# A change to a kernel

A Trainium2 kernel in Tile for eight cores. Each change is traced through the code before it is run; then its result is given, and at the end why.

## The inputs

From the reference program:

~~~python
D_MODEL = 2048
BATCH = 1
SEQ = 256
DEPTH = 2
HEAD_DIM = 128
N_A = DEPTH // 2
N_B = DEPTH - N_A
N_HEADS_A = 12
N_KV_A = 2
HPG_A = N_HEADS_A // N_KV_A
CMP_LEN = 32
CMP_STRIDE = 16
CMP_HIDDEN = 256
SLC_BLK = 64
N_SEL = 16
WIN_A = 512
Q_BLK_A = 64
DIL_CONFIGS = ((128, 1), (512, 4), (2048, 16))
N_DIL_GROUPS = len(DIL_CONFIGS)
DIL_HEADS = 4
N_KV_B = DIL_HEADS
Q_BLK_B = 128
N_MEM = 256
N_MEM_HEADS = 4
D_FF = -(-(8 * D_MODEL) // (3 * 256)) * 256
ROPE_THETA = 10000.0
EPS = 1e-6
NEG_INF = -1e30
TINY = 1e-30
A_Q = N_HEADS_A * HEAD_DIM
A_KV = 6 * N_KV_A * HEAD_DIM
A_GATE = 3 * N_HEADS_A
MEM_Q = N_MEM_HEADS * HEAD_DIM
A_IN = A_Q + A_KV + A_GATE + MEM_Q
A_OUT_IN = A_Q + MEM_Q
B_Q = N_DIL_GROUPS * DIL_HEADS * HEAD_DIM
B_IN = B_Q + MEM_Q
B_OUT_IN = DIL_HEADS * HEAD_DIM + MEM_Q
kernel_name = "yoco_nsa_dilated_mem_swiglu"
~~~

The reference program's inputs, by name, type and shape, before any split over the cores:

~~~text
x: bfloat16 [1, 256, 2048]
mem: bfloat16 [1, 256, 2048]
a_norm_attn: bfloat16 [1, 2048]
a_w_in: bfloat16 [1, 2048, 3620]
a_gate_bias: bfloat16 [1, 36]
a_cmp_pe_k: bfloat16 [1, 32, 128]
a_cmp_w1_k: bfloat16 [1, 4096, 256]
a_cmp_w2_k: bfloat16 [1, 256, 128]
a_cmp_pe_v: bfloat16 [1, 32, 128]
a_cmp_w1_v: bfloat16 [1, 4096, 256]
a_cmp_w2_v: bfloat16 [1, 256, 128]
a_norm_mem: bfloat16 [1, 2048]
a_w_mem_kv: bfloat16 [1, 2048, 1024]
a_w_out: bfloat16 [1, 2048, 2048]
a_norm_ffn: bfloat16 [1, 2048]
a_w_gate: bfloat16 [1, 2048, 5632]
a_w_up: bfloat16 [1, 2048, 5632]
a_w_down: bfloat16 [1, 5632, 2048]
kv_norm: bfloat16 [2048]
w_kv_shared: bfloat16 [2048, 1024]
b_norm_attn: bfloat16 [1, 2048]
b_w_in: bfloat16 [1, 2048, 2048]
b_norm_mem: bfloat16 [1, 2048]
b_w_mem_kv: bfloat16 [1, 2048, 1024]
b_w_out: bfloat16 [1, 1024, 2048]
b_norm_ffn: bfloat16 [1, 2048]
b_w_gate: bfloat16 [1, 2048, 5632]
b_w_up: bfloat16 [1, 2048, 5632]
b_w_down: bfloat16 [1, 5632, 2048]
final_norm: bfloat16 [2048]
~~~

## The kernel

This version passes the check below. Parts that the changes do not touch are left out, as marked.

~~~python
import numpy as np
import ml_dtypes
import concourse.bass as bass
from concourse import mybir
S8 = ("core_a", "core_b", "hbm")
BF = mybir.dt.bfloat16
H = mybir.dt.float16
HS = 1.0 / 16
F32 = mybir.dt.float32
ACT = mybir.ActivationFunctionType
OP = mybir.AluOpType
X = mybir.AxisListType.X
G8 = [list(range(8))]
D = 2048
KT = 16
T = 128
# ... lines 17 to 44 left out
MA0, MA1, MC0, MC1, MB0, MB1, MEND = 0, 128, 384, 391, 406, 406 + 384, 406 + 384 + 768
def _consts():
# ... lines 47 to 50 left out
    masks = np.zeros((8, 128, MEND), np.float32)
    for c in range(8):
        for h in range(2):
# ... lines 54 to 58 left out
            masks[c, 0:96, (MA0, MA1)[h]:(MA0, MA1)[h] + n] = np.tile(causal, (6, 1))
            nb = (NB0, NB)[h]
            ends = np.arange(nb) * 16 + 31
            cm = np.where(ends[None, :] <= t[:, None], 0.0, NEG)
            masks[c, 0:96, (MC0, MC1)[h]:(MC0, MC1)[h] + nb] = np.tile(cm, (6, 1))
            dist = t[:, None] - keys[None, :]
            for g, (w, r) in enumerate(((128, 1), (512, 4), (2048, 16))):
                ok = (dist >= 0) & (dist <= w) & (dist % r == 0)
                m = np.where(ok, 0.0, NEG)
                off = (MB0, MB1)[h] + g * n
                for hh in range(4):
                    masks[c, 32 * hh:32 * hh + 16, off:off + n] = m
# ... lines 71 to 76 left out
    hm = np.zeros((96, 6), np.float32)
    for i in range(96):
        hm[i, i // 16] = 1.0
    bf = ml_dtypes.bfloat16
    return (np.ascontiguousarray(cs.reshape(128, 512)).astype(np.float32), masks.astype(bf), flags,
            hm, np.eye(128, dtype=np.float32).astype(bf))
def kernel(tc, ins, outs):
    nc = tc.nc
    out = outs[0]
    V, A, P, PE = nc.vector, nc.scalar, nc.gpsimd, nc.tensor
    cs_np, mk_np, fl_np, hm_np, id_np = _consts()
    cs_d = nc.inline_tensor(cs_np, name="c_cs")
    mk_d = nc.inline_tensor(mk_np, name="c_masks")
    fl_d = nc.inline_tensor(fl_np, name="c_flags")
    hm_d = nc.inline_tensor(hm_np, name="c_hm")
    id_d = nc.inline_tensor(id_np, name="c_id")
    sp = nc.sync.partition_id()
    vp = nc.vector.partition_id()
    with tc.sbuf_pool(name="sb", bufs=1) as sb, tc.sbuf_pool(name="wk", bufs=2) as wk, \
            tc.psum_pool(name="ps", bufs=1) as ps, tc.manual_schedule():
        SY = mybir.DependencyInfo(mybir.DependencyClass.Sync, mybir.DependencyReason.DATA)
        chain = []
        def ld(o, i):
# ... lines 100 to 106 stand in the diff
            chain.append(d)
            return d
        def bank(name, dt=F32):
            return ps.tile([128, 512 if dt == F32 else 1024], dt, name=name, tag="b", bufs=8)
        early2 = sb.tile([128, 2 * KT * FF], BF, name="early2", tag="wgu")
        xin = [early2[:, D * h:D * h + D] for h in range(2)]
        ident = sb.tile([128, 128], BF, name="ident")
        gsrc0 = sb.tile([16, 128], BF, name="gsrc0")
        gsrc = sb.tile([86, 128], BF, name="gsrc")
        cs = sb.tile([128, 2, 256], F32, name="cs")
        fl = sb.tile([128, 6], F32, name="fl")
        gnames = ("a_norm_attn", "a_norm_mem", "kv_norm", "b_norm_attn", "b_norm_mem", "a_norm_ffn", "b_norm_ffn", "final_norm")
        def ld_gain(i):
            n = gnames[i]
            v = ins[n] if n in ("kv_norm", "final_norm") else ins[n][0]
            o = 16 * i if i < 5 else 80 + 2 * (i - 5)
            ld(gsrc[o:o + (16 if i < 5 else 2), :], v.rearrange("(k p) -> k p", p=128))
        ld(xin[0], ins["x"][0, 0:128, :])
        lds(ident[:], id_d[:, :])
        lds(gsrc0[:], ins["a_norm_attn"][0].rearrange("(k p) -> k p", p=128))
        ld(xin[1], ins["x"][0, 128:256, :])
        win = ins["a_w_in"][0].rearrange("(k p) c -> p k c", p=128)
        wkt = sb.tile([128, KT, 128], BF, name="wkt")
        ok_ = sp * 128 + ((sp + 2) // 8) * 256 + 1536
        ld(wkt[:], win[:, :, bass.ds(ok_, 128)])
        wv = sb.tile([128, KT, 64], BF, name="wv")
        ov = sp * 64 + (sp // 4) * 256 + 2304
        ld(wv[:], win[:, :, bass.ds(ov, 64)])
        ld(fl[:], fl_d[bass.ds(sp, 1)].rearrange("a p f -> p (a f)"))
        ld(cs[:].rearrange("p a t -> p (a t)"), cs_d[:, :])
        wq = sb.tile([128, KT, 256], BF, name="wq")
        oq = sp * 256 + ((sp + 2) // 8) * 1572
        ld(wq[:], win[:, :, bass.ds(oq, 256)])
# ... lines 140 to 146 stand in the diff
        for i in range(4):
            ld_gain(i)
        xo = wk.tile([128, 2, 256], BF, name="xo", tag="qc")
        ld(xo[:], ins["x"][0, :, bass.ds(sp * 256, 256)].rearrange("(t p) c -> p t c", p=128))
# ... lines 151 to 159 stand in the diff
        ld(hm[:], hm_d[:, :])
        masks = sb.tile([128, MEND], BF, name="masks")
        ld(masks[:, 0:MB0], mk_d[bass.ds(sp, 1)].rearrange("a p f -> p (a f)")[:, 0:MB0])
        for i, n in enumerate("kv"):
            ld(w2[:, i], ins[f"a_cmp_w2_{n}"][0].rearrange("(t p) c -> p t c", p=128))
        for i in range(4, 8):
# ... lines 166 to 172 stand in the diff
            src = ins[f"{l}_w_out"][0].rearrange("(k p) c -> p k c", p=128)
            for k in range(0, kt, 4):
                ldw(t[:, k:k + 4], src[:, k:k + 4])
            return t
        def new_gu(l):
            t = sb.tile([128, 2 * KT * FF], BF, name=f"wgu{l}", tag="wgu")
            return t[:].rearrange("p (k c) -> p k c", k=KT)
        def load_gu(l, t, k0, k1):
            gs = ins[f"{l}_w_gate"][0].rearrange("(k p) c -> p k c", p=128)
            us = ins[f"{l}_w_up"][0].rearrange("(k p) c -> p k c", p=128)
            for k in range(k0, k1, 2):
                ldw(t[:, k:k + 2, 0:FF], gs[:, k:k + 2])
                ldw(t[:, k:k + 2, FF:2 * FF], us[:, k:k + 2])
        def load_dn(l):
            wdt = sb.tile([128, 6, D], BF, name=f"wdown{l}", tag="wdown")
            ds_ = ins[f"{l}_w_down"][0]
            for k in range(5):
                for j in range(2):
                    ldw(wdt[:, k, 1024 * j:1024 * j + 1024], ds_[128 * k:128 * k + 128, 1024 * j:1024 * j + 1024])
            ldw(wdt[0:64, 5, :], ds_[640:704, :])
# ... lines 193 to 198 left out
        load_gu("a", wgua, 4, KT)
        identh = sb.tile([128, 128], H, name="identh")
        V.tensor_copy(identh[:], ident[:])
# ... lines 202 to 210 left out
        for h in range(2):
            V.tensor_copy(exp6[:, h].rearrange("p (a b) -> p a b", a=6), ident[0:32, 16 * h:16 * h + 16].unsqueeze(1).to_broadcast([32, 6, 16]))
        ones8 = onesf[0:8, :]
        def warm(n):
            p = bank("warm")
            for _ in range(n):
                PE.matmul(p[:, 0:512], lhsT=ident[:], rhs=ident[:].unsqueeze(1).to_broadcast([128, 4, 128]), start=True, stop=True)
# ... lines 218 to 222 left out
        def g_at_rows():
            tp = bank("tpg", BF)
# ... lines 225 to 227 left out
        def gain_rows():
            tp = bank("tpg", BF)
            PE.transpose(tp[:, 0:86], gsrc[:], ident[0:86, 0:86])
            V.tensor_copy(gains[:], tp[:, 0:86])
        _, g_mem, g_kv, g_b, g_memb = (gains[:, 16 * i:16 * i + 16] for i in range(5))
        g_ffa, g_ffb, g_fin = (gains[:, 80 + 2 * i:82 + 2 * i] for i in range(3))
        def rope_base(i, h):
            t = wk.tile([128, 2, 128], F32, name="rt", tag="rt", bufs=4)
            tok = slice(128 * h, 128 * h + 128)
            P.tensor_scalar(out=t[:, 0], in0=cs[:, 0, tok], scalar1=fl[:, 2 * i:2 * i + 1], scalar2=fl[:, 2 * i + 1:2 * i + 2],
                            op0=OP.mult, op1=OP.add)
            P.tensor_scalar(out=t[:, 1], in0=cs[:, 1, tok], scalar1=fl[:, 2 * i:2 * i + 1], scalar2=None, op0=OP.mult)
            return t
        def rope_scale(t, rb):
            V.tensor_tensor(out=t[:], in0=t[:], in1=rb.unsqueeze(1).to_broadcast([128, 2, 128]), op=OP.mult)
        def bcast_col(col, dst):
            dgf = wk.tile([128, 128], F32, name="dgf", tag="rb", bufs=1)
            V.tensor_scalar(out=dgf[:], in0=ident[:], scalar1=col, scalar2=None, op0=OP.mult)
            p = bank("rbp")
            PE.matmul(p[:, 0:128], lhsT=onesf[:], rhs=dgf[:], start=True, stop=True)
# ... lines 248 to 262 stand in the diff
                tpx = bank("tpx", BF).rearrange("p (k t) -> p k t", k=8)
                for k in range(8):
                    PE.transpose(tpx[:, k], xin[h][:, 128 * (8 * j + k):128 * (8 * j + k) + 128], ident[:])
                banks.append(tpx)
            if h == 0:
                g_at_rows()
# ... lines 269 to 275 stand in the diff
            for k in range(k0, k1):
                V.scalar_tensor_tensor(out=xlo[:, k, tok], in0=xb[h][0][k // 8][:, k % 8], scalar=g_at[:, k:k + 1], in1=xT[:, k, tok], op0=OP.mult, op1=OP.subtract)
        def prep_r1(h):
            ss = xb[h][1]
            rc_ = sb.tile([128, 1], F32, name=f"rxc{h}")
            V.tensor_scalar(out=ss[:, 1:2], in0=ss[:, 0:1], scalar1=1.0 / D, scalar2=EPS, op0=OP.mult, op1=OP.add)
            P.tensor_tensor(out=rc_[:], in0=ss[:, 1:2], in1=mhalf[:], op=OP.pow)
            rxc[h] = rc_
        def prep_r2(h):
            rb_ = wk.tile([128, 128], F32, name=f"rxb{h}", tag=f"r{h}", bufs=1)
# ... lines 286 to 289 left out
        def blend(pst, n, dst):
            tb = wk.tile([128, 256], H, name="blt", tag="blt", bufs=1)
            A.activation(out=tb[:, 0:n * 128], in_=pst, func=ACT.Copy)
            tq = bank("tpb", H)
            for i in range(n):
                PE.transpose(tq[:, 128 * i:128 * i + 128], tb[:, 128 * i:128 * i + 128], identh[:])
            V.tensor_scalar(out=dst, in0=tq[:, 0:n * 128], scalar1=fl[:, 5:6], scalar2=None, op0=OP.mult)
            V.scalar_tensor_tensor(out=dst, in0=tb[:, 0:n * 128], scalar=fl[:, 4:5], in1=dst, op0=OP.mult, op1=OP.add)
        def fold(t, g):
            for k in range(KT):
                A.activation(out=t[:, k].bitcast(H), in_=t[:, k], func=ACT.Copy, scale=g[:, k:k + 1])
                yield
        mshs = {}
        def mem_norm_a(h):
# ... lines 304 to 310 stand in the diff
        def mem_norm_b(h):
            sh = memin[h].bitcast(H)
            V.tensor_scalar(out=sh, in0=memin[h], scalar1=mshs[h][:, 1:2], scalar2=None, op0=OP.mult)
        def mem_norm_c(h):
            tok = slice(128 * h, 128 * h + 128)
            sh = memin[h].bitcast(H)
            for j in range(2):
# ... lines 318 to 328 stand in the diff
            b = wk.tile([128, 2, 128], F32, name="rb", tag="rb", bufs=1)
            p3 = pst.rearrange("p (i t) -> p i t", i=n)
            co, si = (tab[:, j].unsqueeze(1).to_broadcast([128, n, 128]) for j in range(2))
            V.tensor_tensor(out=b[0:64, 0:n], in0=p3[64:128], in1=si[64:128], op=OP.mult)
            V.tensor_tensor(out=b[64:128, 0:n], in0=p3[0:64], in1=si[0:64], op=OP.mult)
            V.tensor_tensor(out=a[:, 0:n], in0=p3, in1=co, op=OP.mult)
            return a, b
        def bcast(cc, sem, o, i, **kw):
            inc = cc.remote_dma_broadcast_einops(o, i, remote_sem=sem, **kw)
            cc.wait_inc(sem, inc, acquire=[o])
        class Stat:
            def __init__(self, ssall, name):
                self.ss, self.name = ssall, name
            def a(self):
                p = bank("str")
                PE.matmul(p[:, 0:1], lhsT=self.ss, rhs=ones8[:, 0:1], start=True, stop=True)
                rc = wk.tile([128, 2], F32, name="rcs", tag="rc")
                V.tensor_scalar(out=rc[:, 0:1], in0=p[:, 0:1], scalar1=HS * HS / D, scalar2=HS * HS * EPS, op0=OP.mult, op1=OP.add)
                P.tensor_tensor(out=rc[:, 1:2], in0=rc[:, 0:1], in1=mhalf[:], op=OP.pow)
                self.dgf = wk.tile([128, 128], F32, name="dgf", tag="rb", bufs=1)
                V.tensor_scalar(out=self.dgf[:], in0=ident[:], scalar1=rc[:, 1:2], scalar2=None, op0=OP.mult)
            def b(self):
                self.r = wk.tile([128, 128], F32, name=self.name, tag="r" + self.name[-1], bufs=1)
                p = bank("rbp")
# ... lines 353 to 356 left out
        def send_h(cc, sems, h, gain, dst, ssdst):
            hsrc = hT[h]
            hb = wk.tile([128, 2, T], H, name="hb", tag="hb", bufs=1)
            sqt = wk.tile([128, 2, T], BF, name="sqt", tag="sqt", bufs=1)
            if gain is None:
                V.tensor_scalar(out=hb[:], in0=hsrc[:], scalar1=HS, scalar2=None, op0=OP.mult)
            else:
                for f in range(2):
                    V.tensor_scalar(out=hb[:, f], in0=hsrc[:, f], scalar1=gain[:, f:f + 1], scalar2=HS, op0=OP.mult, op1=OP.mult)
            A.activation(out=sqt[:], in_=hsrc[:], func=ACT.Square)
            bcast(cc, sems[0], dst, hb[:], repeat="R p f t -> S p R f t")
            p = bank("sts")
# ... lines 369 to 380 left out
        def gu_gen(h, w, rhs, stat):
# ... lines 382 to 390 left out
            for pr, mts in enumerate(((5, 0, 6, 1, 7), (2, 8, 3, 9), (4, 10))):
# ... lines 392 to 404 left out
                th = wk.tile([128, 2, T], F32, name="th", tag="th", bufs=1)
                U, G, W = bk["U"], bk["G"], bk.get("W")
# ... lines 407 to 434 left out
        def dn_gen(cc, dn, sems, h, wdt):
            act = acts[h]
            for f in range(2):
                part = wk.tile([128, 8, T], H, name="part", tag="part")
                for s4 in range(2):
# ... lines 440 to 450 left out
                    else:
                        V.tensor_copy(o, p[:])
                        bcast(cc, sems[f], dn[f], part[:], rearrange="R p S t -> S p R t")
# ... lines 454 to 460 left out
        def mem_attn(qpads, kvm, osend, nh0):
# ... lines 462 to 473 left out
            dg = wk.tile([128, 128], H, name="dgm", tag="dgm")
# ... lines 475 to 488 left out
        ba = {}
# ... lines 490 to 495 left out
            ba["ss", h] = xtile("a", "ss", h, [8, T], F32)
            ba["hid", h] = xtile("a", "hid", h, [128, 8, 64])
        for f in range(2):
            ba["dn", 0, f] = xtile("a", f"dn{f}", 0, [128, 8, T])
        ba["h2", 0] = xtile("a", "h2", 0, [128, 8, 2, T])
        ba["ss2", 0] = xtile("a", "ss2", 0, [8, T], F32)
        ba["mem"] = sb.tile([128, 8, 256], H, name="mem_alla", tag="mem_all")
        def run(g):
            for _ in g:
                pass
        hsil = sb.tile([128, 2, 2, 2, NB], H, name="hsil")
        pe = sb.tile([128, 8], F32, name="pe")
        mss = [sb.tile([128, 256], H, name=f"ms{l}") for l in range(2)]
        gates = sb.tile([96, 2, 2, 3], F32, name="gates")
        with tc.collective(replica_groups=G8, shared_outs=[t[:] for t in ba.values()], sems=19) as cc:
# ... lines 511 to 515 left out
            prep_lo(0, 0, 16)
# ... lines 517 to 519 left out
            def kv_mm(h):
                tok = slice(128 * h, 128 * h + 128)
                p = bank("kvp")
                for i, xx in enumerate((xT, xlo)):
                    for k in range(KT):
                        PE.matmul(p[:, 0:128], lhsT=wkt[:, k], rhs=xx[:, k, tok], start=(k == 0 and i == 0), stop=(k == KT - 1 and i == 1))
                for k in range(KT):
                    PE.matmul(p[:, 128:192], lhsT=xT[:, k, tok], rhs=wv[:, k], start=(k == 0), stop=(k == KT - 1))
                pkv[h] = p
            def kv_ev(h):
                p = pkv[h]
                kvs = wk.tile([128, 2, 128], H, name="kvs", tag="kvs")
                vs = wk.tile([128, 64], H, name="vs", tag="vs")
                a, b = rope(p[:, 0:128], 1, rta[h][0])
                V.tensor_tensor(out=a[:, 0], in0=a[:, 0], in1=b[:, 0], op=OP.add)
                A.activation(out=kvs[:, 0], in_=a[:, 0], func=ACT.Copy)
                A.activation(out=vs[:], in_=p[:, 128:192], func=ACT.Copy, scale=rxc[h][:])
                V.tensor_tensor(out=kvs[:, 1], in0=a[:, 0], in1=kvs[:, 0], op=OP.subtract)
# ... lines 538 to 547 stand in the diff
            def q_ev(h):
                p = pqa[h]
                qs = wk.tile([128, 8, 2, 2, 16], H, name="qs", tag="qs")
                a, b = rope(p[:, 0:256], 2, rta[h][1])
                V.tensor_tensor(out=a[:], in0=a[:], in1=b[:], op=OP.add)
                a4 = a[:].rearrange("p i (s t) -> p i s t", s=8)
                qv = qs[:].rearrange("p s w i t -> p w i s t")
                A.activation(out=qv[:, 0], in_=a4, func=ACT.Copy)
                V.tensor_tensor(out=qv[:, 1], in0=a4, in1=qv[:, 0], op=OP.subtract)
                bcast(cc, next(sem), ba["q", h][:], qs[:].rearrange("p s w i t -> p s (w i) t"), rearrange="R p S i t -> S p R i t")
            def gate_mm():
                xq = wk.tile([128, KT, 32], H, name="xq", tag="xq", bufs=1)
                for h in range(2):
                    V.tensor_tensor(out=xq[:, :, 16 * h:16 * h + 16], in0=xT[:, :, bass.ds(vp * 16 + 128 * h, 16)],
                                    in1=rxb[h][:, bass.ds(vp * 16, 16)].unsqueeze(1).to_broadcast([128, KT, 16]), op=OP.mult)
                p = bank("gps")
                for k in range(KT):
                    PE.matmul(p[0:32, 0:36], lhsT=xq[:, k], rhs=wg[:, k], start=(k == 0), stop=False)
                PE.matmul(p[0:32, 0:36], lhsT=ones_r[0:1, 0:32], rhs=gb[:], start=False, stop=True)
                g16 = wk.tile([32, 36], F32, name="g16", tag="g16", bufs=1)
                V.tensor_copy(g16[:], p[0:32, 0:36])
                return g16
            def gate_ev(g16):
                p = bank("gps2")
                for h in range(2):
                    PE.matmul(p[0:96, 36 * h:36 * h + 36], lhsT=exp6[:, h], rhs=g16[:], start=True, stop=True)
                gm = wk.tile([96, 4, 6, 3], F32, name="gm", tag="gm", bufs=1)
                V.tensor_tensor(out=gm[:], in0=p[0:96, 0:72].rearrange("p (g h b) -> p g h b", g=4, h=6),
                                in1=hm[:].unsqueeze(1).unsqueeze(3).to_broadcast([96, 4, 6, 3]), op=OP.mult)
                gt = gates[:].rearrange("p h g b -> p (h g) b")
                V.reduce_sum(out=gt, in_=gm[:].rearrange("p g h b -> p g b h"), axis=X)
                A.activation(out=gt, in_=gt, func=ACT.Tanh, scale=0.5)
                V.tensor_scalar(out=gt, in0=gt, scalar1=1.0, scalar2=0.5, op0=OP.add, op1=OP.mult)
            def comp_hid(h):
                kv = ba["kv", h]
                nb, b0 = (7, 0) if h == 0 else (8, 7)
                V.tensor_tensor(out=ctile[:, :, 128 * h:128 * h + 128], in0=kv[:, 0:4, 0], in1=kv[:, 0:4, 1], op=OP.add)
                xs = wk.tile([128, 4, 4, 8], H, name="xs", tag="xs", bufs=1)
                for l in range(4):
                    V.tensor_tensor(out=xs[:, l, :, 0:nb].rearrange("p (a g) b -> p a g b", a=2),
                                    in0=ctile[:, :, bass.ds(vp * 4 + (l + 16 * b0), nb, step=16)].rearrange("p (a g) b -> p a g b", a=2),
                                    in1=pe[:, l:8:4].unsqueeze(2).unsqueeze(3).to_broadcast([128, 2, 2, nb]), op=OP.add)
                p = bank("hps")
                n2 = 2 * nb
                for kvi in range(2):
                    for ht in range(2):
                        o = (2 * kvi + ht) * 16
                        for l in range(4):
                            PE.matmul(p[:, o:o + n2], lhsT=w1[:, kvi, l, 128 * ht:128 * ht + 128],
                                      rhs=xs[:, l, 2 * kvi:2 * kvi + 2, 0:nb], start=(l == 0), stop=(l == 3))
                hs = wk.tile([128, 64], H, name="hs", tag="hs", bufs=1)
                if nb == 7:
                    V.memset(hs[:], 0.0)
                V.tensor_copy(hs[:].rearrange("p (a n) -> p a n", a=4)[:, :, 0:n2], p[:, 0:64].rearrange("p (a n) -> p a n", a=4)[:, :, 0:n2])
                bcast(cc, next(sem), ba["hid", h][:], hs[:], repeat="R p f -> S p R f")
            def attn_a(h):
                qa = ba["q", h]
# ... lines 605 to 611 left out
                nb, b0 = (7, 0) if h == 0 else (8, 7)
                nblk = NB0 if h == 0 else NB
                kvt = [ba["kv", i] for i in range(nk)]
# ... lines 615 to 618 left out
                for g in range(2):
                    sc = bank("sca")
                    PE.matmul(sc[0:96, 0:2 * n], lhsT=ident[0:96, 0:96], rhs=masks[0:96, moff:moff + n].unsqueeze(1).to_broadcast([96, 2, n]), start=True, stop=False)
                    for br in range(2):
                        for kt in range(nk):
                            o = br * n + kt * 128
                            for a_, b_ in ((0, 0), (0, 1), (1, 0)):
                                PE.matmul(sc[0:96, o:o + 128], lhsT=ql[g][a_], rhs=kvt[kt][:, 4 + 2 * br + g, b_], start=False, stop=(br == 1 and kt == nk - 1 and a_ == 1))
                    scs.append(sc)
                yield
# ... lines 629 to 644 stand in the diff
                        PE.matmul(p[:, 16 * g:16 * g + nblk], lhsT=w2[:, 0, ht], rhs=hsil[:, 0, ht, g, 0:nblk], start=(ht == 0), stop=(ht == 1))
                    for ht in range(2):
                        PE.matmul(p[0:nblk, 64 + 128 * g:192 + 128 * g], lhsT=hsil[:, 1, ht, g, 0:nblk], rhs=w2[:, 1, ht], start=(ht == 0), stop=(ht == 1))
                kc = wk.tile([128, 2, 16], H, name="kc", tag="kc")
                vc = wk.tile([16, 256], H, name="vc", tag="vc")
                V.tensor_scalar(out=kc[:, :, 0:nblk], in0=p[:, 0:32].rearrange("p (g b) -> p g b", g=2)[:, :, 0:nblk], scalar1=0.5, scalar2=None, op0=OP.mult)
                sc2 = bank("sc2")
                for g in range(2):
                    o = 16 * g
                    PE.matmul(sc2[0:96, o:o + nblk], lhsT=ident[0:96, 0:96], rhs=masks[0:96, coff:coff + nblk], start=True, stop=False)
                    for w in range(2):
                        PE.matmul(sc2[0:96, o:o + nblk], lhsT=ql[g][w], rhs=kc[:, g, 0:nblk], start=False, stop=(w == 1))
                V.tensor_scalar(out=vc[0:nblk, :], in0=p[0:nblk, 64:320], scalar1=0.5, scalar2=None, op0=OP.mult)
                yield
                V.reduce_max(out=mx[:, :, 0], in_=sc2[0:96, 0:32].rearrange("p (g b) -> p g b", g=2)[:, :, 0:nblk], axis=X)
                V.tensor_scalar(out=ng, in0=st[:, 0:6], scalar1=-1e20, scalar2=-SCALE, op0=OP.max, op1=OP.mult)
# ... lines 661 to 663 left out
                for g in range(2):
                    pr = prt[:, g]
                    for br in range(2):
                        A.activation(out=pr[:, br, 0:n], in_=scs[g][0:96, br * n:br * n + n], func=ACT.Exp, scale=SCALE, bias=ng[:, 3 * g + 1 + br:3 * g + 2 + br], accum_out=den[:, 3 * g + 1 + br:3 * g + 2 + br])
                    A.activation(out=pc[:, g, 0:nblk], in_=sc2[0:96, 16 * g:16 * g + nblk], func=ACT.Exp, scale=SCALE, bias=ng[:, 3 * g:3 * g + 1], accum_out=den[:, 3 * g:3 * g + 1])
                    prs.append(pr)
                yield
                V.tensor_scalar(out=den, in0=den, scalar1=TINY, scalar2=None, op0=OP.max)
                V.reciprocal(out=sca, in_=den)
                V.tensor_tensor(out=sca, in0=sca, in1=gates[:, h].rearrange("p g b -> p (g b)"), op=OP.mult)
                V.tensor_scalar(out=sca, in0=sca, scalar1=1.0, scalar2=None, op0=OP.min)
                dgs, pts = [], []
# ... lines 676 to 683 stand in the diff
                            i = br * nk + kt
                            PE.matmul(pt[:, 96 * i:96 * i + 96], lhsT=prs[g][:, br, 128 * kt:128 * kt + 128], rhs=dg[:, 1 + br], start=True, stop=True)
                    PE.matmul(pt2[0:nblk, 96 * g:96 * g + 96], lhsT=pc[:, g, 0:nblk], rhs=dg[:, 0], start=True, stop=True)
                    pq = wk.tile([128, 4, 96], H, name="pts", tag="pts")
                    A.activation(out=pq[:, 0:2 * nk].rearrange("p a b -> p (a b)"), in_=pt[:, 0:192 * nk], func=ACT.Copy)
                    pts.append(pq)
                yield
                pcs = wk.tile([16, 192], H, name="pcs", tag="pcs", bufs=1)
                V.tensor_copy(pcs[0:nblk], pt2[0:nblk, 0:192])
                po = bank("poa")
                for g in range(2):
                    og = po[:, 96 * g:96 * g + 96]
                    for br in range(2):
                        for kt in range(nk):
                            i = br * nk + kt
                            r0 = 2 * g + 4 * br
                            PE.matmul(og, lhsT=ba["v", kt][:, r0:r0 + 2].rearrange("p r f -> p (r f)"), rhs=pts[g][:, i], start=(i == 0), stop=False)
                    PE.matmul(og, lhsT=vc[0:nblk, 128 * g:128 * g + 128], rhs=pcs[0:nblk, 96 * g:96 * g + 96], start=False, stop=True)
                yield
                V.tensor_copy(os_[:, 0:12, :].rearrange("p a b -> p (a b)"), po[:, 0:192])
            osa = [sb.tile([128, 16, 16], H, name=f"osend{h}") for h in range(2)]
            def attn_a_mem(h):
                yield from mem_attn([qpad[h][:, 0], qpad[h][:, 1]], ba["mem"], osa[h], 12)
            def steps(g, n):
                for _ in range(n):
                    next(g)
            def weave(main, side, every):
                for i, _ in enumerate(main):
                    if i % every == every - 1:
# ... lines 713 to 753 stand in the diff
            next(m0)
            next(a1)
            next(m0)
            next(a0)
            next(m0)
            next(a0)
            next(a1)
# ... lines 761 to 774 stand in the diff
            out_proj(0, ba["o", 0], wouta, 16)
            send_h(cc, [next(sem), next(sem)], 0, g_ffa, ba["hg", 0][:], ba["ss", 0][:])
            next(m1)
            next(a1)
            run(a1)
            run(m1)
            bcast(cc, next(sem), ba["o", 1][:], osa[1][:], repeat="R p n t -> S p R n t")
            def fold_b():
                fk, fq = fold(wkvb, g_kv), fold(winb, g_b)
                while True:
                    n = [next(f, 0) for f in (fk, fq, fq)]
                    if 0 in n:
                        run(fk)
                        run(fq)
                        return
# ... lines 790 to 799 stand in the diff
            weave(dn_gen(cc, [t[:] for t in dna], [next(sem), next(sem)], 0, wdna), fb, 1)
            G = gu_gen(1, wgua, ba["hg", 1], sA[1])
            for _ in range(4):
                next(G)
                next(fb, None)
            dn_fin(dna, 0)
            send_h(cc, [next(sem), next(sem)], 0, None, ba["h2", 0][:], ba["ss2", 0][:])
            for _ in range(5):
                next(G)
                next(fb, None)
            run(fb)
        bb = {}
        for f in range(2):
            bb["dna", f] = xtile("a", f"dn{f}", 1, [128, 8, T])
        bb["h2a"] = xtile("a", "h2", 1, [128, 8, 2, T])
        bb["ss2a"] = xtile("a", "ss2", 1, [8, T], F32)
        bb["o"] = sb.tile([128, 2, 8, 8, 16], H, name="o_allb", tag="w1")
        for h in range(2):
            bb["q", h] = xtile("b", "q", h, [128, 8, 2, 16])
            bb["kv", h] = sb.tile([128, 8, 128], H, name=f"kv_allb{h}", tag=f"dn{h}_all0")
            bb["hg", h] = sb.tile([128, 8, 2, T], H, name=f"hg_allb{h}", tag=f"o_all{h}")
            bb["ss", h] = sb.tile([8, T], F32, name=f"ss_allb{h}", tag=f"ss_all{h}")
            bb["dn", h] = sb.tile([128, 2, 8, T], H, name=f"dn_allb{h}", tag=f"kv_all{h}")
            bb["h2", h] = sb.tile([128, 8, 2, T], H, name=f"h2_allb{h}", tag=("hg_all0", "h2_all0")[h])
            bb["ss2", h] = sb.tile([8, T], F32, name=f"ss2_allb{h}", tag=("ss2_all0", "ss2_b1")[h])
        bb["mem"] = sb.tile([128, 8, 256], H, name="mem_allb", tag="mem_all")
        sB = [Stat(ba["ss2", 0][:], "rB0"), Stat(bb["ss2a"][:], "rB1")]
        h2a = [ba["h2", 0], bb["h2a"]]
        pk, pq = {}, {}
        def mm_k(h):
            hin = h2a[h]
            pk[h] = bank("kvb")
            for k in range(KT):
                PE.matmul(pk[h][:, 0:128], lhsT=wkvb[:, k].bitcast(H), rhs=hin[:, k // 2, k % 2], start=(k == 0), stop=(k == KT - 1))
        def mm_q(h):
            hin = h2a[h]
            pq[h] = bank("qb")
            for i in range(2):
                for k in range(KT):
                    PE.matmul(pq[h][:, 128 * i:128 * i + 128], lhsT=winb[:, k, 128 * i:128 * i + 128].bitcast(H), rhs=hin[:, k // 2, k % 2], start=(k == 0), stop=(k == KT - 1))
# ... lines 840 to 855 left out
        def attn_b(h):
# ... lines 857 to 887 left out
            dg = wk.tile([128, 128], H, name="dgm", tag="dgm")
# ... lines 889 to 912 left out
        with tc.collective(replica_groups=G8, shared_outs=[t[:] for t in bb.values()], sems=23) as cc:
# ... lines 914 to 918 left out
            bcast(cc, next(sem), bb["mem"][:], mss[1][:], repeat="R p f -> S p R f")
# ... lines 920 to 941 left out
            send_h(cc, [next(sem), next(sem)], 0, g_ffb, bb["hg", 0][:], bb["ss", 0][:])
            next(b1)
            sF = [Stat(bb["ss", h][:], f"rA{h}") for h in range(2)]
            G = gu_gen(0, wgub, bb["hg", 0], sF[0])
# ... lines 946 to 958 left out
            send_h(cc, [next(sem), next(sem)], 1, g_ffb, bb["hg", 1][:], bb["ss", 1][:])
            run(Dn)
            G = gu_gen(1, wgub, bb["hg", 1], sF[1])
# ... lines 962 to 966 left out
            def final(h):
# ... lines 968 to 972 left out
                for j in range(2):
                    tpx = bank("tpf", H).rearrange("p (k t) -> p k t", k=8)
# ... lines 975 to 990 left out
~~~

## The check

Each version is built for the chip and then run in the instruction-level simulator with its race detector on. The run must end, and the outputs must be finite and agree with the reference within bounds. A version can fail by a data race, a semaphore race, a deadlock, NaN or inf, wrong values, a read of memory that it has not written, or a refusal by the build. The simulator fills memory that was never written with NaN and refuses most reads of bytes that still belong to an earlier tile. Tile gives a tile its slot at its first write; tiles of one tag take their slots in the order in which the code first writes them, while other ready work may be reordered; a deadlock over slots is found when the kernel is built.

## Change 1, to the kernel above

~~~diff
--- before.py
+++ after.py
@@ -100,7 +100,7 @@
             return nc.sync.dma_start(out=o, in_=i)
         def lds(o, i):
             return nc.scalar.dma_start(out=o, in_=i)
-        def ldw(o, i, depth=3):
+        def ldw(o, i, depth=2):
             d = nc.sync.dma_start(out=o, in_=i)
             if len(chain) >= depth:
                 tc.add_manual_dep(d.ins, chain[-depth].ins.name, SY, reason="paced load")
@@ -140,7 +140,7 @@
         early = sb.tile([128, 6 * D], H, name="early", tag="wdown")
         memin = [early[:, 8192 + 2048 * h:10240 + 2048 * h].bitcast(BF) for h in range(2)]
         for h in range(2):
-            ld(memin[h], ins["mem"][0, 128 * h:128 * h + 128, :])
+            ldw(memin[h], ins["mem"][0, 128 * h:128 * h + 128, :])
         pes = sb.tile([8, 128], BF, name="pes")
         ld(pes[0:4, :], ins["a_cmp_pe_k"][0])
         ld(pes[4:8, :], ins["a_cmp_pe_v"][0])
@@ -151,9 +151,9 @@
         w1 = sb.tile([128, 2, 4, 256], BF, name="w1")
         w2 = sb.tile([128, 2, 2, 128], BF, name="w2")
         for i, n in enumerate("kv"):
-            ld(w1[:, i], ins[f"a_cmp_w1_{n}"][0].rearrange("(l p) c -> p l c", p=128))
+            ldw(w1[:, i], ins[f"a_cmp_w1_{n}"][0].rearrange("(l p) c -> p l c", p=128))
         wg = sb.tile([128, KT, 36], BF, name="wg")
-        ld(wg[:], win[:, :, 3072:3108])
+        ldw(wg[:], win[:, :, 3072:3108])
         gb = sb.tile([1, 36], BF, name="gb")
         ld(gb[:], ins["a_gate_bias"][:, :])
         hm = sb.tile([96, 6], F32, name="hm")
@@ -166,7 +166,9 @@
             ld_gain(i)
         wmem = [sb.tile([128, KT, 128], BF, name="wmema", tag="wmem"), sb.tile([128, KT, 128], BF, name="wmemb", tag="wkt")]
         def load_wmem(l):
-            ldw(wmem[l][:], ins["ab"[l] + "_w_mem_kv"][0].rearrange("(k p) c -> p k c", p=128))
+            src = ins["ab"[l] + "_w_mem_kv"][0].rearrange("(k p) c -> p k c", p=128)
+            for k in range(0, KT, 4):
+                ldw(wmem[l][:, k:k + 4], src[:, k:k + 4])
         def load_wout(l):
             kt = 16 if l == "a" else 8
             t = sb.tile([128, kt, 256], BF, name=f"wout{l}", tag="wq")
@@ -248,15 +250,19 @@
             V.tensor_copy(dst, p[:, 0:128])
         xT = sb.tile([128, KT, 256], H, name="xT", tag="xT")
         xlo = early[:, 0:4096].rearrange("p (k t) -> p k t", k=KT)
-        memT = early[:, 4096:8192].rearrange("p (k t) -> p k t", k=KT)
-        ctile = early[:, 8192:10240].bitcast(F32).rearrange("p (a t) -> p a t", a=4)
+        sqj = early[:, 4096:6144]
+        mT0 = sb.tile([128, KT, 128], H, name="mT0", tag="h2_all1")
+        mT1 = [sb.tile([128, 8, 128], H, name=f"mT1{j}", tag=f"dn{j}_all1") for j in range(2)]
+        def mT(h, j):
+            return mT0[:, 8 * j:8 * j + 8] if h == 0 else mT1[j][:]
+        ctile = early[:, 6144:8192].bitcast(F32).rearrange("p (a t) -> p a t", a=4)
         hT = [sb.tile([128, 2, T], F32, name=f"hT{h}") for h in range(2)]
         rxb, rxc, xb, rta = {}, {}, {}, {}
         def prep_x(h):
             tok = slice(128 * h, 128 * h + 128)
             ss = wk.tile([128, 4], F32, name="ssx")
             if h == 0:
-                V.scalar_tensor_tensor(out=memT[:, :, tok], in0=xin[h].rearrange("p (k t) -> p k t", k=KT), scalar=1.0,
+                V.scalar_tensor_tensor(out=sqj.rearrange("p (k t) -> p k t", k=KT), in0=xin[h].rearrange("p (k t) -> p k t", k=KT), scalar=1.0,
                                        in1=xin[h].rearrange("p (k t) -> p k t", k=KT), op0=OP.mult, op1=OP.mult, accum_out=ss[:, 0:1])
             banks = []
             for j in range(2):
@@ -269,7 +275,7 @@
             for k in range(KT):
                 A.activation(out=xT[:, k, tok], in_=banks[k // 8][:, k % 8], func=ACT.Copy, scale=g_at[:, k:k + 1])
             if h == 1:
-                A.activation(out=memT[:, :, tok], in_=xin[h].rearrange("p (k t) -> p k t", k=KT), func=ACT.Square, accum_out=ss[:, 0:1])
+                A.activation(out=sqj.rearrange("p (k t) -> p k t", k=KT), in_=xin[h].rearrange("p (k t) -> p k t", k=KT), func=ACT.Square, accum_out=ss[:, 0:1])
             xb[h] = (banks, ss)
         def prep_lo(h, k0, k1):
             tok = slice(128 * h, 128 * h + 128)
@@ -304,7 +310,7 @@
             tok = slice(128 * h, 128 * h + 128)
             src = memin[h]
             ss = wk.tile([128, 2], F32, name="ss")
-            A.activation(out=memT[:, :, tok], in_=src.rearrange("p (k t) -> p k t", k=KT), func=ACT.Square, accum_out=ss[:, 0:1])
+            A.activation(out=sqj.rearrange("p (k t) -> p k t", k=KT), in_=src.rearrange("p (k t) -> p k t", k=KT), func=ACT.Square, accum_out=ss[:, 0:1])
             V.tensor_scalar(out=ss[:, 1:2], in0=ss[:, 0:1], scalar1=1.0 / D, scalar2=EPS, op0=OP.mult, op1=OP.add)
             P.tensor_tensor(out=ss[:, 1:2], in0=ss[:, 1:2], in1=mhalf[:], op=OP.pow)
             mshs[h] = ss
@@ -318,11 +324,12 @@
                 tpx = bank("tph", H).rearrange("p (k t) -> p k t", k=8)
                 for k in range(8):
                     PE.transpose(tpx[:, k], sh[:, 128 * (8 * j + k):128 * (8 * j + k) + 128], identh[:])
-                A.activation(out=memT[:, 8 * j:8 * j + 8, tok], in_=tpx, func=ACT.Copy)
+                A.activation(out=mT(h, j), in_=tpx, func=ACT.Copy)
         def mem_kv(l, dst):
             p = bank("mkv")
             for k in range(KT):
-                PE.matmul(p[:, 0:256], lhsT=wmem[l][:, k].bitcast(H), rhs=memT[:, k], start=(k == 0), stop=(k == KT - 1))
+                for h in range(2):
+                    PE.matmul(p[:, 128 * h:128 * h + 128], lhsT=wmem[l][:, k].bitcast(H), rhs=mT(h, k // 8)[:, k % 8], start=(k == 0 and h == 0), stop=(k == KT - 1 and h == 1))
             blend(p[:, 0:256], 2, dst)
         def rope(pst, n, tab):
             a = wk.tile([128, 2, 128], F32, name="ra", tag="ra")
@@ -538,10 +545,12 @@
                 bcast(cc, next(sem), ba["kv", h][:], kvs[:], repeat="R p w f -> S p R w f")
                 bcast(cc, next(sem), ba["v", h][:], vs[:], repeat="R p f -> S p R f")
             pqa = {}
-            def q_mm(h):
+            def q_mm(h, heads=(0, 1)):
                 tok = slice(128 * h, 128 * h + 128)
-                p = pqa[h] = bank("qp")
-                for i in range(2):
+                if 0 in heads:
+                    pqa[h] = bank("qp")
+                p = pqa[h]
+                for i in heads:
                     for j, xx in enumerate((xT, xlo)):
                         for k in range(KT):
                             PE.matmul(p[:, 128 * i:128 * i + 128], lhsT=wq[:, k, 128 * i:128 * i + 128], rhs=xx[:, k, tok], start=(k == 0 and j == 0), stop=(k == KT - 1 and j == 1))
@@ -629,16 +638,17 @@
                 st = wk.tile([96, 24], F32, name="sta", tag="sta")
                 mx = st[:, 0:6].rearrange("p (g b) -> p g b", g=2)
                 ng, den, sca = st[:, 6:12], st[:, 12:18], st[:, 18:24]
+                hr = bank("hr")
+                for rr in range(8):
+                    PE.matmul(hr[:, 0:64], lhsT=identh[:], rhs=ba["hid", h][:, rr], start=(rr == 0), stop=(rr == 7))
+                th = wk.tile([128, 64], F32, name="thc", tag="thc", bufs=1)
+                A.activation(out=th[:], in_=hr[:, 0:64], func=ACT.Tanh, scale=0.5)
                 for g in range(2):
                     V.reduce_max(out=mx[:, g, 1:3], in_=scs[g][0:96, 0:2 * n].rearrange("p (a n) -> p a n", a=2), axis=X)
-                hr = wk.tile([128, 64], F32, name="hr", tag="hr")
-                V.reduce_sum(out=hr[:], in_=ba["hid", h][:].rearrange("p r f -> p f r"), axis=X)
-                th = wk.tile([128, 64], F32, name="thc", tag="thc", bufs=1)
-                A.activation(out=th[:], in_=hr[:], func=ACT.Tanh, scale=0.5)
                 for g in range(2):
                     V.scalar_tensor_tensor(out=hsil[:].rearrange("p a t g b -> p (a t) g b")[:, :, g, b0:b0 + nb],
                                            in0=th[:].rearrange("p (a n) -> p a n", a=4)[:, :, g * nb:g * nb + nb], scalar=1.0,
-                                           in1=hr[:].rearrange("p (a n) -> p a n", a=4)[:, :, g * nb:g * nb + nb], op0=OP.add, op1=OP.mult)
+                                           in1=hr[:, 0:64].rearrange("p (a n) -> p a n", a=4)[:, :, g * nb:g * nb + nb], op0=OP.add, op1=OP.mult)
                 p = bank("cps")
                 for g in range(2):
                     for ht in range(2):
@@ -676,8 +686,8 @@
                 pt2 = bank("ptc")
                 for g in range(2):
                     dg = wk.tile([96, 3, 96], H, name="dg", tag="dg")
-                    for br in (1, 2, 0):
-                        V.tensor_scalar(out=dg[:, br], in0=identh[0:96, 0:96], scalar1=sca[:, 3 * g + br:3 * g + br + 1], scalar2=None, op0=OP.mult)
+                    V.tensor_tensor(out=dg[:], in0=identh[0:96, 0:96].unsqueeze(1).to_broadcast([96, 3, 96]),
+                                    in1=sca[:, 3 * g:3 * g + 3].unsqueeze(2).to_broadcast([96, 3, 96]), op=OP.mult)
                     pt = bank("pta")
                     for br in range(2):
                         for kt in range(nk):
@@ -713,41 +723,43 @@
                         next(side, None)
             kv_mm(0)
             prep_r2(0)
-            prep_lo(1, 0, 16)
+            prep_lo(1, 0, 8)
+            kv_ev(0)
+            prep_lo(1, 8, 16)
             prep_r1(1)
-            kv_ev(0)
             kv_mm(1)
             prep_r2(1)
             mem_norm_a(0)
             mem_norm_a(1)
             kv_ev(1)
-            gain_rows()
+            q_mm(0)
+            q_ev(0)
+            q_mm(1, (0,))
             tp = bank("tpp", BF)
             PE.transpose(tp[:, 0:8], pes[:], ident[0:8, 0:8])
             V.tensor_copy(pe[:], tp[:, 0:8])
+            comp_hid(0)
+            q_mm(1, (1,))
+            g16 = gate_mm()
+            mem_norm_b(0)
+            mem_norm_b(1)
+            q_ev(1)
+            comp_hid(1)
+            gain_rows()
+            for h in range(2):
+                mem_norm_c(h)
+            gate_ev(g16)
             for h in range(2):
                 tpx = bank("tpx", BF).rearrange("p (k t) -> p k t", k=8)
                 for f in range(2):
                     PE.transpose(tpx[:, f], xo[:, h, 128 * f:128 * f + 128], ident[:])
                 V.tensor_copy(hT[h][:], tpx[:, 0:2])
-            mem_norm_b(0)
-            mem_norm_b(1)
-            q_mm(0)
-            mem_norm_c(0)
-            q_ev(0)
-            g16 = gate_mm()
-            q_mm(1)
+            a0, a1, m0, m1 = attn_a(0), attn_a(1), attn_a_mem(0), attn_a_mem(1)
+            next(a0)
             run(fold(wmem[0], g_mem))
-            comp_hid(0)
-            mem_norm_c(1)
-            gate_ev(g16)
-            q_ev(1)
-            comp_hid(1)
             mem_kv(0, mss[0][:])
             bcast(cc, next(sem), ba["mem"][:], mss[0][:], repeat="R p f -> S p R f")
             rtb = [(rope_base(2, h), rope_base(0, h)) for h in range(2)]
-            a0, a1, m0, m1 = attn_a(0), attn_a(1), attn_a_mem(0), attn_a_mem(1)
-            next(a0)
             next(a0)
             next(a1)
             next(a0)
@@ -761,14 +773,14 @@
             run(a0)
             run(m0)
             bcast(cc, next(sem), ba["o", 0][:], osa[0][:], repeat="R p n t -> S p R n t")
-            run(fold(wmem[1], g_memb))
-            mem_kv(1, mss[1][:])
             wdna = load_dn("a")
             ld(masks[:, MB0:], mk_d[bass.ds(sp, 1)].rearrange("a p f -> p (a f)")[:, MB0:])
             winb = sb.tile([128, KT, 256], BF, name="winb", tag="xT")
-            ldw(winb[:], ins["b_w_in"][0].rearrange("(k p) c -> p k c", p=128))
+            for k in range(0, KT, 4):
+                ldw(winb[:, k:k + 4], ins["b_w_in"][0].rearrange("(k p) c -> p k c", p=128)[:, k:k + 4])
             wkvb = sb.tile([128, KT, 128], BF, name="wkvb", tag="wkt")
-            ldw(wkvb[:], ins["w_kv_shared"].rearrange("(k p) c -> p k c", p=128))
+            for k in range(0, KT, 4):
+                ldw(wkvb[:, k:k + 4], ins["w_kv_shared"].rearrange("(k p) c -> p k c", p=128)[:, k:k + 4])
             next(m1)
             next(a1)
             next(m1)
@@ -790,10 +802,15 @@
                     yield
             sA = [Stat(ba["ss", h][:], f"rA{h}") for h in range(2)]
             G = gu_gen(0, wgua, ba["hg", 0], sA[0])
-            steps(G, 4)
+            steps(G, 3)
             out_proj(1, ba["o", 1], wouta, 16)
             send_h(cc, [next(sem), next(sem)], 1, g_ffa, ba["hg", 1][:], ba["ss", 1][:])
-            run(G)
+            fm = fold(wmem[1], g_memb)
+            for _ in G:
+                next(fm, None)
+                next(fm, None)
+            run(fm)
+            mem_kv(1, mss[1][:])
             woutb = load_wout("b")
             dna = [ba["dn", 0, f] for f in range(2)]
             fb = fold_b()
~~~

### Trace

1. Hunks in order.
- `ldw` default depth 3→2.
- `memin`, `w1` and `wg` move from `ld` to `ldw`.
- `load_wmem` is split into four pieces of four k.
- `memT` is replaced by `sqj` (in `early`) plus `mT0` (tag `h2_all1`) and `mT1[j]` (tags `dn0_all1`, `dn1_all1`); `ctile` moves to `early[:, 6144:8192]`.
- The squares in `prep_x` and `mem_norm_a` go to `sqj`; `mem_norm_c` writes `mT(h, j)`.
- `mem_kv` loops over two halves in one bank.
- `q_mm` takes `heads`.
- `attn_a` sums `hid` by identity matmuls into bank `hr`.
- `dg` is built by one `tensor_tensor`.
- The order in the first collective changes.
- The b-side fold and `mem_kv(1)` move behind the loads of `winb` and `wkvb`; those loads are split.
- `steps(G, 4)` becomes 3.

2. Pacing. `d` depends on `chain[-depth]` when `len(chain) >= depth`. First trips: `memin[0]` and `memin[1]` see lengths 0 and 1, so no edge. `w1` k sees length 2 and waits on `memin[0]`; `w1` v waits on `memin[1]`. Every edge points to an earlier DMA, so the chain alone has no cycle. The four pieces of `wmem[l]` cover k 0:4, 4:8, 8:12 and 12:16, which is all of KT.

3. The layout of `early`, 12288 fp16 elements. `xlo` holds 0:4096, `sqj` 4096:6144, `ctile` 6144:8192, `memin[0]` 8192:10240, `memin[1]` 10240:12288. Nothing overlaps. `ctile` is 2048 fp16, hence 1024 fp32, hence [4, 256]. `sqj` is 16 by 128. This matters because `comp_hid(0)` now runs before `mem_norm_b` and `mem_norm_c`; in the old layout `ctile` lay on `memin[0]`, and now it does not. The four writers of `sqj` (V once, A three times) write junk and are ordered by Tile as write after write.

4. Slots of the `mT` tiles. `mT0` is 16×128×2 = 4096 bytes, and `xtile("a", "h2", 1, [128, 8, 2, T])` is also 4096. `mT1[j]` is 2048 bytes, as is a `[128, 8, T]` tile. The body of `xtile` is left out, but `bb["kv", h]` names `dn{h}_all0`, which fits the naming. Do the old and new owners overlap? The `bb` tiles are made after the first collective's block, and `mem_kv(1)`, the last reader of `mT`, is inside that block. The new owners' writes come later, after the release.

5. `mem_kv`. k=0, h=0 has start: the Trainium skill's PSUM page says this clears the written bits of the whole bank on the written quadrants, then writes columns 0:128. k=0, h=1 has no start: its columns 128:256 have clear bits, so it overwrites. k=1 to 15 add in both halves; at k=8 `mT(1, 1)[:, 0]` is `mT1[1][:, 0]`. stop is on the last only, and blend reads 0:256 afterwards. All accumulating writes are from PE, in order. The values agree with the old single N=256 matmul.

6. `q_mm(1, (0,))` makes `pqa[1]`; `q_mm(1, (1,))` reuses it. The start of head 1 clears bits but not data, and head 0 had finished. `q_ev(1)` follows both. The bank is held across `tpp`, `hps` and `gps`, which are few.

7. The `hr` bank. `lhsT=identh[:]`, `rhs=ba["hid", h][:, rr]` is [128, 64] fp16, start at rr=0 and stop at rr=7: the sum over eight ranks in fp32. `A.activation` reads PSUM; the two `scalar_tensor_tensor` ops have one PSUM input (`in1`) and SBUF `in0`, which the page allows. Slices for nb=7: g=1 takes 7:14 of 16; for nb=8, 8:16. `hs` is zeroed for nb=7, so no unwritten columns arrive. Banks: can the new one exceed eight? `hr` may still be held when `cps` takes its slot, but its last accessor comes before the g=1 matmuls of `cps`, which stand ahead of `sc2`, so `hr` is gone when `sc2` takes its slot; the stage's old peak of two beyond `scs` still governs.

8. `dg`: in0 [96, 3, 96] fp16 with a repeated middle, in1 `sca[:, 3g:3g+3]` fp32 with a repeated last dimension. Entry br gets `sca[3g+br]`, as before. Both inputs start at partition 0, so the two-input quadrant hazard does not arise. Mixed dtypes already appear in `kvs[:, 1]`'s subtract.

9. The reorder, names first. `kv_ev(0)` needs `rta[0]` and `rxc[0]`, from the h=0 preparations before it. `q_ev(0)` follows `prep_r2(0)`. `comp_hid(0)` needs `pe`, copied just above it, and `ba["kv", 0]`, sent by `kv_ev(0)`. `comp_hid(1)` reads `ctile` across both halves, and h=0 was written earlier. `gain_rows()` now follows `q_ev(1)`, but its first reader is `fold(wmem[0], g_mem)`, after it. `gate_ev` follows `gate_mm`. `rtb` takes four `rt` slots after both `q_ev` calls have used `rta`. `a0` is created after `osa`. The number of `next(sem)` calls is unchanged and every core makes them in the same order.

10. The riskiest move. `wmemb`, `wkvb` and `wkt` share the single slot of tag `wkt`. `ldw(wkvb[:, k:k + 4], ...)` now stands before `fm = fold(wmem[1], g_memb)` and `mem_kv(1, ...)`, which still use `wmemb`. Is that a read of a lost tile? No: the slot goes to `wkvb` at its first write, which must wait for the release of `wmemb`, and that depends on all its accessors.

11. Does that wait close a cycle? Up to `mem_kv(1)` the needs include `wouta`, `wgua`, the `o`, `hg` and `ss` broadcasts and `wmemb`. Readers of `wkvb` begin with `fb = fold_b()`, stepped only after `mem_kv(1)`. `wdna` and `winb` precede `wkvb` in the chain, and `load_wout("b")` comes after `mem_kv(1)`. So no printed dependency runs from `wkvb` to a reader of `wmemb`. Could later issues be stuck behind the blocked load? Under `tc.manual_schedule()` later `nc.sync` loads stay behind it, but the other engines' queues go on, and no printed reader of `wmemb` needs one of those later loads. The base shows the same shape: `load_gu("a", wgua, 4, KT)` writes tag `wgu` above the `prep_x` calls that read `xin` in `early2`, tag `wgu`. The queue that carries remote broadcasts is not printed; that remains a small doubt.

12. `winb` (tag `xT`) waits for `xT`'s last readers, `q_mm`, `gate_mm` and `kv_mm`, all earlier. `wdna` (tag `wdown`) waits for `early`, whose printed readers are also earlier.

13. `for _ in G` with two `next(fm, None)` per trip, then `run(fm)`: all 16 folds finish before `mem_kv(1)`. `mss[1]` is written before the second collective sends it. With `steps(G, 3)` the banks held over `out_proj(1)` rest on left-out lines; one stage less gives no printed excess.

14. Weighing. No wrong index, lost order or illegal operand was found. The riskiest new access is the write of `wkvb` ahead of the last reads of `wmemb`. It is closed by slot release and by `fb = fold_b()` standing after `mem_kv(1, mss[1][:])`. The forecast is a pass, with deadlock over that slot as the remaining risk.

Verdict before the run: it passes the check (chance of passing: 75 in 100).

### Result

The version passed the check.

## Why change 1 passed

A near version produced NaN or inf:

~~~text
concourse.bass_interp.WorkerFailure: Worker process crashed during simulation: 1 (exit code 1), 2 (exit code 1), 3 (exit code 1), 4 (exit code 1), 5 (exit code 1), 6 (exit code 1), 7 (exit code 1), 8 (exit code 1)
Worker 1 raised bass_rust.NonfiniteError: early_127 has 246 nan elements, 0.093841552734375%
(The other workers' errors are in this exception's `raised`, and on stderr.)
~~~

From that version to this one:

~~~diff
--- before.py
+++ after.py
@@ -143,10 +143,10 @@
             ldw(memin[h], ins["mem"][0, 128 * h:128 * h + 128, :])
         pes = sb.tile([8, 128], BF, name="pes")
-        ldw(pes[0:4, :], ins["a_cmp_pe_k"][0])
-        ldw(pes[4:8, :], ins["a_cmp_pe_v"][0])
+        ld(pes[0:4, :], ins["a_cmp_pe_k"][0])
+        ld(pes[4:8, :], ins["a_cmp_pe_v"][0])
         for i in range(4):
             ld_gain(i)
         xo = wk.tile([128, 2, 256], BF, name="xo", tag="qc")
-        ldw(xo[:], ins["x"][0, :, bass.ds(sp * 256, 256)].rearrange("(t p) c -> p t c", p=128))
+        ld(xo[:], ins["x"][0, :, bass.ds(sp * 256, 256)].rearrange("(t p) c -> p t c", p=128))
         w1 = sb.tile([128, 2, 4, 256], BF, name="w1")
         w2 = sb.tile([128, 2, 2, 128], BF, name="w2")
@@ -156,11 +156,11 @@
         ldw(wg[:], win[:, :, 3072:3108])
         gb = sb.tile([1, 36], BF, name="gb")
-        ldw(gb[:], ins["a_gate_bias"][:, :])
+        ld(gb[:], ins["a_gate_bias"][:, :])
         hm = sb.tile([96, 6], F32, name="hm")
-        ldw(hm[:], hm_d[:, :])
+        ld(hm[:], hm_d[:, :])
         masks = sb.tile([128, MEND], BF, name="masks")
-        ldw(masks[:, 0:MB0], mk_d[bass.ds(sp, 1)].rearrange("a p f -> p (a f)")[:, 0:MB0])
+        ld(masks[:, 0:MB0], mk_d[bass.ds(sp, 1)].rearrange("a p f -> p (a f)")[:, 0:MB0])
         for i, n in enumerate("kv"):
-            ldw(w2[:, i], ins[f"a_cmp_w2_{n}"][0].rearrange("(t p) c -> p t c", p=128))
+            ld(w2[:, i], ins[f"a_cmp_w2_{n}"][0].rearrange("(t p) c -> p t c", p=128))
         for i in range(4, 8):
             ld_gain(i)
@@ -256,5 +256,5 @@
         def mT(h, j):
             return mT0[:, 8 * j:8 * j + 8] if h == 0 else mT1[j][:]
-        ctile = early[:, 8192:10240].bitcast(F32).rearrange("p (a t) -> p a t", a=4)
+        ctile = early[:, 6144:8192].bitcast(F32).rearrange("p (a t) -> p a t", a=4)
         hT = [sb.tile([128, 2, T], F32, name=f"hT{h}") for h in range(2)]
         rxb, rxc, xb, rta = {}, {}, {}, {}
~~~

The likeliest break is that `comp_hid(0)` now runs before `mem_norm_b(0)` and `mem_norm_c(0)`. It writes `ctile`, while the mem input in `early` is still to be read by `mem_norm_b(0)`. `memin[0]` is `early[:, 8192:10240]`. The line `ctile = early[:, 6144:8192].bitcast(F32)` keeps them apart, just above `sqj` (4096:6144) and `xlo` (0:4096).

The near version had `ctile` at 8192:10240, exactly `memin[0]`. There `comp_hid(0)` put fp32 sums over the bytes, and `mem_norm_b(0)` then read them as bf16. Tile orders the accesses as written, so this is no race, only the wrong contents. The message names `early_127`; 246 elements at 0.093841552734375% means 262144 = 128 × 2048, the size of one `memin` view. The instruction is not named; `mem_norm_b(0)` is likely. The 512 fp32 values per partition leave 65536 low halves, and about 1 in 256 random bf16 patterns has a full exponent, near 246.

Before the change `ctile` lay on `memin[0]` too, but `comp_hid(0)` came after `mem_norm_c(0)`, its last reader. The deciding rule, that a view of one tile carries no protection of its contents beyond program order, follows from the code and fits the message.

The trace in hindsight. The forecast was right. Step 3 decided it: it laid out `early`, saw that `comp_hid(0)` now precedes `mem_norm_b`, and noted that "in the old layout `ctile` lay on `memin[0]`". Step 14 ranked the `wkvb` slot as riskier, but step 3 had closed the real risk. Step 4 rested on the unseen body of `xtile`, step 11 on unseen `wgua` and `prep_x` lines, and step 13 on left-out `gu_gen` lines. The pass settles, for the build and simulator, the slot doubt of steps 10 and 11 and the bank doubt of step 13; a chip was not run.

To carry over. When a reorder moves a write into a scratch view of a shared tile ahead of other work, list every view of that tile by element range and check that no overlapping view still has readers to come.
